# A change to a kernel

A Trainium2 kernel in Tile. Each change is traced through the code before it is run; then its result is given, and at the end why.

## The inputs

From the reference program:

~~~python
D_MODEL = 1024
BATCH = 1
SEQ = 1024
DEPTH = 2
HEAD_DIM = 64
DIL_PATTERNS = ((128, 1), (512, 4), (2048, 16))
DIL_HEADS = 4
N_DIL_SUB = DIL_HEADS * len(DIL_PATTERNS)
DIL_QKV = N_DIL_SUB * HEAD_DIM
DIL_OUT = DIL_HEADS * HEAD_DIM
DIL_BLOCK = 64
WIN_HALF = 128
WIN_BLOCK = 128
WIN_Q = D_MODEL
WIN_Q_HEADS = WIN_Q // HEAD_DIM
WIN_KV_HEADS = 4
WIN_KV = WIN_KV_HEADS * HEAD_DIM
N_BRANCH = 2
SPLITS = (DIL_QKV, 2 * DIL_QKV, 3 * DIL_QKV,
          3 * DIL_QKV + WIN_Q, 3 * DIL_QKV + WIN_Q + WIN_KV, 3 * DIL_QKV + WIN_Q + 2 * WIN_KV)
IN_COLS = 3 * DIL_QKV + WIN_Q + 2 * WIN_KV + N_BRANCH * D_MODEL
N_EXPERTS = 16
CAPACITY_FACTOR = 2
D_EXPERT = 1024
RMS_EPS = 1e-6
NEG_INF = -1e30
kernel_name = "hybrid_dilated_window_ec_moe_encoder"
_drawn_inputs = setup_inputs
def setup_inputs(seed: int = 0) -> dict:
    key = jax.random.key(seed)
    ks = jax.random.split(key, 14)
    f = jnp.float32
    return {
        "x": jax.random.normal(ks[0], (BATCH, SEQ, D_MODEL), f),
        "norm_mix": 1.0 + 0.02 * jax.random.normal(ks[1], (DEPTH, D_MODEL), f),
        "w_in": jax.random.normal(ks[2], (DEPTH, D_MODEL, IN_COLS), f) * D_MODEL ** -0.5,
        "w_branch_a": jax.random.normal(ks[3], (DEPTH, DIL_OUT, D_MODEL), f) * DIL_OUT ** -0.5,
        "w_branch_b": jax.random.normal(ks[4], (DEPTH, WIN_Q, D_MODEL), f) * WIN_Q ** -0.5,
        "b_gate": 0.1 * jax.random.normal(ks[5], (DEPTH, N_BRANCH * D_MODEL), f),
        "sink_logit": 0.5 * jax.random.normal(ks[6], (DEPTH, WIN_Q_HEADS), f),
        "w_out": jax.random.normal(ks[7], (DEPTH, D_MODEL, D_MODEL), f) * D_MODEL ** -0.5,
        "norm_ffn": 1.0 + 0.02 * jax.random.normal(ks[8], (DEPTH, D_MODEL), f),
        "w_router": jax.random.normal(ks[9], (DEPTH, D_MODEL, N_EXPERTS), f) * D_MODEL ** -0.5,
        "w_expert_gate": jax.random.normal(ks[10], (DEPTH, N_EXPERTS, D_MODEL, D_EXPERT), f) * D_MODEL ** -0.5,
        "w_expert_up": jax.random.normal(ks[11], (DEPTH, N_EXPERTS, D_MODEL, D_EXPERT), f) * D_MODEL ** -0.5,
        "w_expert_down": jax.random.normal(ks[12], (DEPTH, N_EXPERTS, D_EXPERT, D_MODEL), f) * D_EXPERT ** -0.5,
        "norm_final": 1.0 + 0.02 * jax.random.normal(ks[13], (D_MODEL,), f),
    }
def setup_inputs(seed=0):
    import zlib
    import numpy as np
    out = dict(_drawn_inputs(seed))
    spreads = {}
    factors = {'norm_mix': 3.737,
     'b_gate': 3.222,
     'sink_logit': 24.104,
     'norm_final': 7.542,
     'norm_ffn': 2.919}
    for name, (base, spread) in spreads.items():
        noise = np.random.default_rng([zlib.crc32(name.encode()), seed]).standard_normal(out[name].shape)
        drawn = base * np.exp(spread * noise) if base else spread * noise
        out[name] = __import__('jax').numpy.asarray(drawn.astype(out[name].dtype))
    for name, factor in factors.items():
        out[name] = (out[name] * factor).astype(out[name].dtype)
    return out
~~~

## The kernel

This version passes the check below. Parts that the changes do not touch are left out, as marked.

~~~python
from contextlib import ExitStack
import concourse.bass as bass
import concourse.tile as tile
from concourse import mybir
from concourse._compat import with_exitstack
from concourse.masks import make_identity
F32 = mybir.dt.float32
F32R = mybir.dt.float32r
BF = mybir.dt.bfloat16
I32 = mybir.dt.int32
AF = mybir.ActivationFunctionType
ALU = mybir.AluOpType
AX = mybir.AxisListType
P = 128
D = 1024
S = 1024
DEPTH = 2
KD = D // P
NT = S // P
HD = 64
QA = 768
NE = 16
CAP = 128
GATE0 = 3840
BIG = 1e30
# ... lines 26 to 32 stand in the diff
    def __init__(self, ctx, tc, ins, out):
        self.ctx, self.tc, self.nc = ctx, tc, tc.nc
        self.i = ins
        self.out = out
# ... lines 37 to 52 stand in the diff
        return bass.AP(tensor=ap.tensor, offset=ap.offset, ap=[[0, P], [1, n]])
    def build(self):
        ctx, tc, nc = self.ctx, self.tc, self.nc
        self.cp = ctx.enter_context(tc.tile_pool(name="consts", bufs=1))
        self.dr = ctx.enter_context(tc.tile_pool(name="dram", bufs=1, space=bass.MemoryType.DRAM))
        self.psum = ctx.enter_context(tc.tile_pool(name="psum", bufs=1, space=bass.MemoryType.PSUM))
        self.constants()
        h = self.i["x"]
        for l in range(DEPTH):
# ... lines 62 to 68 stand in the diff
    def constants(self):
        nc, cp = self.nc, self.cp
        self.idn = cp.tile([P, P], F32, name="idn")
        make_identity(nc, self.idn)
# ... lines 73 to 78 stand in the diff
        self.baseB = wp.tile([P, 384], F32, name="baseB")
        self.base3 = wp.tile([P, P], F32, name="base3")
        with self.tc.tile_pool(name=f"bt{l}", bufs=1, reuse_waits="tile") as p:
            ri = p.tile([P, 384], I32, name="ri")
            nc.gpsimd.iota(ri, pattern=[[1, 384]], base=-128, channel_multiplier=-1)
            ab = p.tile([P, 384], F32, name="ab")
            nc.vector.tensor_copy(ab, ri)
            nc.scalar.activation(ab, ab, AF.Abs)
            big = p.tile([P, 384], F32, name="big")
            for base, half in ((self.baseA, 64.5), (self.baseB, 128.5)):
                nc.vector.tensor_scalar(big, ab, half, BIG, op0=ALU.is_gt, op1=ALU.mult)
                nc.vector.tensor_tensor(base, ab, big, op=ALU.add)
# ... lines 91 to 93 left out
            nc.vector.tensor_scalar(big[:, 0:P], big[:, 0:P], BIG, None, op0=ALU.mult)
            nc.vector.tensor_tensor(self.base3, ab[:, 128:256], big[:, 0:P], op=ALU.add)
    def select_constants(self):
        nc, cp = self.nc, self.cp
        if self.slot is not None:
            return
        self.cut = cp.tile([P, 12], F32, name="cut")
        self.blk = cp.tile([P, P], BF, name="blk")
        self.idb = cp.tile([P, P], BF, name="idb")
        self.slot = cp.tile([P, 1], F32, name="slot")
        with self.tc.tile_pool(name="cinit", bufs=1, reuse_waits="tile") as p:
# ... lines 105 to 110 left out
            nc.vector.tensor_scalar(self.slot, rf[:, 0, 0:1], 0.5, None, op0=ALU.add)
# ... lines 112 to 115 left out
            for it in range(10):
                k, low = 2.0 ** (12 - 3 * it), it in (4, 9)
                half = 0.5 if it < 5 else 2.0 ** -16
                nc.vector.tensor_scalar(self.cut[:, it:it + 1], c, -k if low else k / 8 - k, half - k if low else -k,
                                        op0=ALU.mult, op1=ALU.add)
            for it, n in ((0, 10), (5, 11)):
                nc.vector.tensor_scalar(self.cut[:, n:n + 1], c, 2.0 ** (12 - 3 * it), -0.5 if it == 0 else -2.0 ** -16,
                                        op0=ALU.mult, op1=ALU.add)
            nc.vector.tensor_copy(self.idb, self.idn)
            for n, src in enumerate((pi, ci)):
                nc.vector.tensor_scalar(src, src, 3, None, op0=ALU.logical_shift_right)
                nc.vector.tensor_copy(rf[:, n], src)
            nc.vector.tensor_tensor(self.blk, rf[:, 0], rf[:, 1], op=ALU.is_equal)
    def layer(self, l, h, hb):
        tc, nc, dr = self.tc, self.nc, self.dr
        self.l = l
        def pool(cx, name, **kw):
# ... lines 133 to 149 stand in the diff
            self.moe(l, hb)
# ... lines 151 to 189 stand in the diff
        self.oC = [dr.tile([P, S], F32, name=f"oC{l}_{c}") for c in range(2)]
        self.oB = [dr.tile([2, P, S], F32, name=f"oB{l}_{v}") for v in range(4)]
        self.gl = [dr.tile([P, S], F32, name=f"gl{l}_{c}") for c in range(16)]
        self.stm = [dr.tile([4 * S], F32, name=f"stm{l}_{g}") for g in range(3)]
        self.std = [dr.tile([4 * S], F32, name=f"std{l}_{g}") for g in range(3)]
        self.wrow = [dr.tile([4, S], F32, name=f"wrow{l}_{g}") for g in range(3)]
    def load_w(self, src):
        nc, p = self.nc, self.wp
        kd = src.shape[0] // P
        raw = p.tile([P, kd, P], F32, tag="raw", name="wraw", bufs=2)
        nc.sync.dma_start(raw, src.rearrange("(k p) c -> p k c", p=P))
        hi = p.tile([P, kd, P], F32R, tag="hi", name="whi", bufs=2)
        lo = p.tile([P, kd, P], F32R, tag="lo", name="wlo", bufs=2)
        self.split(hi, lo, raw)
        return hi, lo
    def mm3(self, ps, pairs, first=True, last=True):
        nc = self.nc
        n = len(pairs)
        for j, (wh, wl, xh, xl) in enumerate(pairs):
            nc.tensor.matmul(ps, wh, xh, start=(first and j == 0), stop=False)
            nc.tensor.matmul(ps, wh, xl, start=False, stop=False)
            nc.tensor.matmul(ps, wl, xh, start=False, stop=(last and j == n - 1))
    def proj(self, col, evac):
        st = {}
        def half(hf):
            def run():
                if hf == 0:
# ... lines 217 to 225 stand in the diff
    @staticmethod
    def pdst(ap, g, hf):
        if g in (0, 3):
            return ap[:, hf * 512:hf * 512 + 512]
        r = (1, 4, 8)[g]
        n = 512 // r
        return ap.rearrange("p (i j) -> p i j", i=r)[:, :, hf * n:hf * n + n]
    @staticmethod
    def psrc(ap, g):
# ... lines 235 to 237 left out
    def proj_q(self, col, g, store):
        nc = self.nc
        def evac(hf, ps):
            if hf == 0:
                if g == 2:
                    store["q"] = self.ap_.tile([P, S], F32, tag="qk", name="q3", bufs=QK)
                else:
                    store["q"] = [self.ap_.tile([P, S], F32R, tag="qk", name="q", bufs=QK) for _ in range(2)]
            q = store["q"]
            if g == 2:
                nc.scalar.activation(self.pdst(q, g, hf), self.psrc(ps, g), AF.Copy, scale=-0.125)
                return
            for o in range(2):
                a, b = 64 * o, 64 * (1 - o)
                hi = self.pdst(q[o][a:a + 64], g, hf)
                src = self.psrc(ps[a:a + 64], g)
                nc.scalar.activation(hi, src, AF.Copy, scale=-0.125)
                nc.vector.scalar_tensor_tensor(self.pdst(q[o][b:b + 64], g, hf), src, -0.125,
                                               hi.bitcast(F32), op0=ALU.mult, op1=ALU.subtract)
        return self.proj(col, evac)
    def proj_k(self, col, g, store):
        nc = self.nc
        def evac(hf, ps):
            if hf == 0:
                if g == 2:
                    store["k"] = self.ap_.tile([P, S], F32, tag="qk", name="k3", bufs=QK)
                else:
                    store["kh"] = [self.ap_.tile([P, S], F32R, tag="qk", name="kh", bufs=QK) for _ in range(2)]
                    store["kl"] = [self.ap_.tile([P, S], F32R, tag="qk", name="kl", bufs=QK) for _ in range(2)]
            if g == 2:
                nc.vector.tensor_copy(self.pdst(store["k"], g, hf), self.psrc(ps, g))
                return
            for o in range(2):
                a, b = 64 * o, 64 * (1 - o)
                kh, kl = store["kh"][o], store["kl"][o]
                src = self.psrc(ps[a:a + 64], g)
                hi = self.pdst(kh[a:a + 64], g, hf)
# ... lines 275 to 280 left out
    def proj_v(self, col, g, c, store):
# ... lines 282 to 285 left out
        def evac(hf, ps):
# ... lines 287 to 295 left out
            V = store["V"]
            for t0 in range(0, nt, 4):
                n = min(4, nt - t0)
                tr = self.ps("tr", "vtr")
# ... lines 300 to 305 left out
                for o in range(2):
                    src = tr[:, :n * P].rearrange("p (t s d) -> p t s d", s=2, d=HD)[:, :, o, :]
                    hi = V[t0 // 4][:, :, 2 * c + o, 0, :]
# ... lines 309 to 311 left out
    def new_V(self, g, store):
# ... lines 313 to 317 left out
        if g == 0:
            q.append(p.tile([P, 1, 4, 2, HD], F32R, tag="V9", name="V9", bufs=1))
# ... lines 320 to 337 left out
    def unit_A(self, g, c, o, u, store, tab, stat, oN):
        nc, p = self.nc, self.ap_
        hs = 2 * c + o
        q, kh, kl, V = store["q"][o], store["kh"][o], store["kl"][o], store["V"]
        sp = self.ps("st", "sA")
        s = [p.tile([P, 384], F32, tag="s", name="sA", bufs=6) for _ in range(2)]
        for j in range(2):
            b = 2 * u + j
            if g == 1:
                k0, pc, tcol, sc = 256 * u, 0, 128 - 128 * j, 0
                n = 256
            else:
                k0, pc, tcol, sc, n = 128 * b - 64, 0, 64, 0, 256
                if b == 0:
                    k0, tcol, sc, n = 0, 128, 64, 192
# ... lines 353 to 364 left out
        tr = self.ps("tr", "trA")
# ... lines 366 to 374 left out
        pl = p.tile([P, w], F32R, tag="pl", name="plA", bufs=2)
# ... lines 376 to 380 left out
        if g == 1:
            plan = [(2 * u, 0), (2 * u + 1, 256)]
        else:
            plan = [(2 * u + 1, 256), (2 * u + 2, 0), (2 * u, 512)]
# ... lines 385 to 394 left out
    def unit_A3(self, c, o, u, store, tab, stat, oN):
        nc, p = self.nc, self.ap_
        hs = 2 * c + o
        a = 64 * o
        q, k, V = store["q"], store["k"], store["V"]
        sp = self.ps("st", "s3")
# ... lines 401 to 411 left out
        tr = self.ps("tr", "tr3")
# ... lines 413 to 422 left out
    def group_stats(self, g, stat):
        nc, p = self.nc, self.ap_
        for hf in range(2):
            tr = self.ps("tr", "trs")
# ... lines 427 to 450 left out
        nc.scalar.activation(m, m, AF.Exp, scale=-1.0)
# ... lines 452 to 473 left out
    def unit_B(self, kv, i, store, tabs):
        nc, p = self.nc, self.ap_
        lo = max(0, i - 1)
        hi = min(NT - 1, i + 1)
# ... lines 478 to 481 left out
        V = store["V"]
        sm = p.tile([P, 16], F32, tag="sm", name="sm", bufs=4)
        ss = []
        for j in range(4):
            q = store["qs"][4 * kv + j]
            sp = self.ps("st", "sB")
# ... lines 488 to 493 left out
        for j in range(4):
            nc.scalar.activation(ss[j][:, :n], ss[j][:, :n], AF.Exp, bias=sm[:, j:j + 1], scale=-1.0,
                                 accum_out=sm[:, 4 + j:5 + j])
# ... lines 497 to 503 left out
        for b in range(nb):
            tr = self.ps("tr", "trB")
# ... lines 506 to 508 left out
            pl = p.tile([P, 512], F32R, tag="pl", name="plB", bufs=2)
# ... lines 510 to 521 left out
    def attention_phase(self, l):
        tc, nc = self.tc, self.nc
        with tc.tile_pool(name=f"at{l}", bufs=1, reuse_waits="tile") as p:
# ... lines 525 to 550 left out
            def b_q(ch):
                st = {}
                th = self.proj_q(3 * QA + ch * P, 0, st)
                def fin(f=th[1]):
# ... lines 555 to 572 left out
            for g in range(3):
# ... lines 574 to 580 left out
                for c in range(2):
                    st = sA[g][c]
# ... lines 583 to 585 left out
                    for o in range(2):
                        hd = 4 * g + 2 * c + o
                        box = {}
                        def mk(o, u, hd, box):
                            def run():
# ... lines 591 to 595 left out
                                if g == 2:
                                    self.unit_A3(c, o, u, st, box["t"], stat, oN)
                                else:
                                    self.unit_A(g, c, o, u, st, box["t"], stat, oN)
# ... lines 600 to 609 left out
            for kv in range(4):
# ... lines 611 to 622 left out
                interleave([mkb(kv, i, box) for i in range(NT)], fill)
# ... lines 624 to 627 left out
    def merge_phase(self, l, p):
        nc, mp, op = self.nc, self.mp, self.op
        i = self.i
        obh, obl = [], []
        for k in range(KD):
            t = p.tile([P, S], F32, tag="ld", name="obr", bufs=4)
            nc.sync.dma_start(t, self.oB[k // 2][k % 2])
            obh.append(op.tile([P, S], F32R, tag=f"Oh{k}", name=f"Oh{k}"))
            obl.append(op.tile([P, S], F32R, tag=f"Ol{k}", name=f"Ol{k}"))
            self.split(obh[k], obl[k], t)
        oah, oal = [], []
        for c in range(2):
            t = p.tile([P, S], F32, tag="ld", name="oar", bufs=4)
            nc.sync.dma_start(t, self.oC[c])
# ... lines 642 to 649 stand in the diff
            nc.sync.dma_start(g0, self.gl[c])
            nc.sync.dma_start(g1, self.gl[KD + c])
            nc.scalar.activation(g0, g0, AF.Sigmoid, bias=self.bg[:, c:c + 1])
            nc.scalar.activation(g1, g1, AF.Sigmoid, bias=self.bg[:, KD + c:KD + c + 1])
            bh, bl = self.load_w(i["w_branch_b"][l][:, c * P:(c + 1) * P])
            ah, al = self.load_w(i["w_branch_a"][l][:, c * P:(c + 1) * P])
            for hf in range(2):
                cs = slice(hf * 512, hf * 512 + 512)
                yb = self.ps("mm", "yb")
                self.mm3(yb[:, :], [(bh[:, k, :], bl[:, k, :], obh[k][:, cs], obl[k][:, cs]) for k in range(KD)])
                ya = self.ps("mm", "ya")
                self.mm3(ya[:, :], [(ah[:, k, :], al[:, k, :], oah[k][:, cs], oal[k][:, cs]) for k in range(2)])
                t1 = p.tile([P, 512], F32, tag="t1", name="t1", bufs=1)
# ... lines 663 to 669 stand in the diff
            nc.sync.dma_start(t, i["w_out"][l][k * P:(k + 1) * P, :])
# ... lines 671 to 681 stand in the diff
        nc.sync.dma_start(gk, i["norm_ffn"][l].rearrange("(k p) -> p k", p=P))
        gff = p.tile([P, D], F32, name="gff")
        nc.sync.dma_start(gff, self.bcast_rows(i["norm_ffn"][l], D))
        nc.vector.tensor_tensor(wr, wr, gk[:, :, None].to_broadcast([P, KD, NE]), op=ALU.mult)
        def post(t, hn, y):
            r = slice(t * P, (t + 1) * P)
            h2 = p.tile([P, D + NE], F32, tag="h2", name="h2", bufs=2)
            ss = p.tile([P, 3], F32, tag="ss", name="ss", bufs=2)
            hT = p.tile([P, KD, P], F32, tag="hT", name="hT", bufs=1)
            lg = self.ps("av", "lg")
            for n in range(2):
                c = slice(n * 512, n * 512 + 512)
                nc.vector.tensor_tensor(hn[:, c], hn[:, c], y[n], op=ALU.add)
                tr = self.ps("tr", "trh")
                for k in range(4):
                    nc.tensor.transpose(tr[:, k * P:(k + 1) * P], hn[:, (4 * n + k) * P:(4 * n + k + 1) * P], self.idn)
                if n:
                    nc.vector.tensor_copy(hT[:, 4 * n:4 * n + 4, :], tr.rearrange("p (k q) -> p k q", k=4))
                else:
                    nc.scalar.activation(hT[:, 4 * n:4 * n + 4, :], tr.rearrange("p (k q) -> p k q", k=4), AF.Copy)
                sq = p.tile([P, 512], F32, tag="sq", name="sq", bufs=1)
                nc.scalar.activation(sq, hn[:, c], AF.Square, accum_out=ss[:, n:n + 1])
                yield
                for k in range(4 * n, 4 * n + 4):
                    nc.tensor.matmul(lg[0:NE, 0:P], wr[:, k, :], hT[:, k, :], start=(k == 0), stop=(k == KD - 1))
                if n == 0:
                    yield
            nc.gpsimd.dma_start(hb[r, :], hn)
            nc.vector.tensor_tensor(ss[:, 2:3], ss[:, 0:1], ss[:, 1:2], op=ALU.add)
            rs = self.rstd(p, ss[:, 2:3])
            lT = p.tile([NE, P], F32, tag="lT", name="lT", bufs=2)
            nc.vector.tensor_copy(lT, lg[0:NE, 0:P])
            yield
            lr = self.ps("tr", "lr")
            nc.tensor.transpose(lr[:, 0:NE], lT, self.idn[0:NE, 0:NE])
            sm = p.tile([P, 4], F32, tag="rsm", name="rsm", bufs=2)
            nc.vector.tensor_reduce(sm[:, 0:1], lr[:, 0:NE], axis=AX.X, op=ALU.max)
            ex = p.tile([P, NE], F32, tag="ex", name="ex", bufs=2)
            nc.vector.tensor_scalar(ex, lr[:, 0:NE], sm[:, 0:1], None, op0=ALU.subtract)
            nc.scalar.activation(ex, ex, AF.Exp, scale=rs, accum_out=sm[:, 2:3])
            nc.vector.reciprocal(sm[:, 3:4], sm[:, 2:3])
            af = h2[:, D:D + NE]
            nc.vector.tensor_scalar(af, ex, sm[:, 3:4], None, op0=ALU.mult)
            a8 = p.tile([P, NE, 8], F32, tag="a8", name="a8", bufs=2)
            nc.vector.tensor_copy(a8, af[:, :, None].to_broadcast([P, NE, 8]))
            if t == NT - 1:
                nc.scalar.activation(h2[:, 0:D], hn, AF.Copy, scale=rs)
                nc.gpsimd.tensor_tensor(h2[:, 0:D], h2[:, 0:D], gff, op=ALU.mult)
            else:
                nc.vector.scalar_tensor_tensor(h2[:, 0:D], hn, rs, gff, op0=ALU.mult, op1=ALU.mult)
                yield
            tr = self.ps("tr", "tra")
# ... lines 734 to 757 stand in the diff
                    pend = post(t, hn, y)
                if (j in (4, 9, 14, 19, 28, 36)) if t == NT - 1 else (j % 7 == 6):
                    next(pend, None)
            if t < NT - 1:
# ... lines 762 to 781 stand in the diff
            nc.vector.tensor_scalar(sm[:, 1:2], cnt[:, 1:2], 2.0, float(S - nd - 2 * CAP + 1), op0=ALU.mult, op1=ALU.add)
            ind = p.tile([P, 1], BF, tag="ind", name="ind", bufs=2)
            nc.vector.tensor_tensor(ind, cnt[:, 0:1], sm[:, 1:2], op=ALU.is_le)
            ds = self.ps("av", "ds")
            nc.tensor.matmul(ds[:, 0:1], self.blk, ind, start=True, stop=True)
            thr = p.tile([P, 1], F32, tag="thr", name="thr", bufs=2)
            nc.vector.scalar_tensor_tensor(thr, ds[:, 0:1], 2.0 ** (12 - 3 * it), sm[:, 0:1], op0=ALU.mult, op1=ALU.add)
            if it == 4:
# ... lines 790 to 798 stand in the diff
        nc.vector.tensor_tensor_scan(ce, eq, eq, 0.0, op0=ALU.add, op1=ALU.max)
# ... lines 800 to 814 stand in the diff
        return ix, sc[:, 3:4]
# ... lines 816 to 822 stand in the diff
        xt = self.transpose_split(p, xe, "xt", 2)
        with self.tc.issue_after(self.last_lo.ins):
            self.nc.vector.tensor_copy(sel[1], xe[:, D + e:D + e + 1])
        return xt
    def transpose_split(self, p, src, tag, bufs):
        nc = self.nc
        hi = p.tile([P, KD, P], F32R, tag=tag + "h", name=tag + "h", bufs=bufs)
        lo = p.tile([P, KD, P], F32R, tag=tag + "l", name=tag + "l", bufs=bufs)
        for n in range(2):
            tr = self.ps("tr", tag)
            for k in range(4):
                nc.tensor.transpose(tr[:, k * P:(k + 1) * P], src[:, (4 * n + k) * P:(4 * n + k + 1) * P], self.idn)
            self.split(hi[:, 4 * n:4 * n + 4, :], lo[:, 4 * n:4 * n + 4, :], tr.rearrange("p (k q) -> p k q", k=4))
        return hi, lo
    def moe(self, l, hb):
# ... lines 838 to 860 stand in the diff
                        order = [(n, q) for n in range(2) for q in trip]
                    for n, (lhs, rhs) in order:
# ... lines 863 to 894 stand in the diff
                            xe = self.gather(p, sel[e + 2][0])
                for n in range(2):
                    c = slice(n * 512, n * 512 + 512)
# ... lines 898 to 930 stand in the diff
_INS = ["x", "norm_mix", "w_in", "w_branch_a", "w_branch_b", "b_gate", "sink_logit", "w_out",
        "norm_ffn", "w_router", "w_expert_gate", "w_expert_up", "w_expert_down", "norm_final"]
def kernel(**inputs):
    import numpy as np
    import concourse.bacc as bacc
    from concourse.bass_utils import run_bass_kernel_spmd
    nc = bacc.Bacc("TRN2", target_bir_lowering=False, num_devices=1, dynamic_dma_scratch_size=4096)
    arrays, ins = {}, {}
    for name in _INS:
        a = np.ascontiguousarray(inputs[name])
        if name == "x":
            a = a.reshape(S, D)
        arrays[f"in_{name}_dram"] = a
        ins[name] = nc.dram_tensor(f"in_{name}_dram", a.shape, mybir.dt.from_np(a.dtype), kind="ExternalInput").ap()
    out = nc.dram_tensor("out_0_dram", (S, D), F32, kind="ExternalOutput").ap()
    with tile.TileContext(nc) as tc:
        tile_trunk(tc, ins, out)
    r = run_bass_kernel_spmd(nc, [arrays], core_ids=[0])
    return r.results[0]["out_0_dram"].reshape(1, S, D)
~~~

## The check

Each version is built for the chip and then run in the instruction-level simulator with its race detector on. The run must end, and the outputs must be finite and agree with the reference within bounds. A version can fail by a data race, a semaphore race, a deadlock, NaN or inf, wrong values, a read of memory that it has not written, or a refusal by the build. The simulator fills memory that was never written with NaN and refuses most reads of bytes that still belong to an earlier tile. Tile gives a tile its slot at its first write; tiles of one tag take their slots in the order in which the code first writes them, while other ready work may be reordered; a deadlock over slots is found when the kernel is built.

## Change 1, to the kernel above

~~~diff
--- before.py
+++ after.py
@@ -26,7 +26,8 @@
 EPS = 1e-6
 QK = 12
 TKD = 512
-RAW = (6, 10, 1, 2)
+POOLT = (2, 5)
+RAW = (12, 16, 8, 2, 2)
 def slope(i, n):
     return 2.0 ** (-8.0 * (i + 1) / n)
 class Trunk:
@@ -37,16 +38,16 @@
         self.build()
     def split(self, hi, lo, src, scale=None):
         nc = self.nc
-        nc.scalar.activation(hi, src, AF.Copy, scale=1.0 if scale is None else scale)
+        self.last_hi = nc.scalar.activation(hi, src, AF.Copy, scale=1.0 if scale is None else scale)
         if scale is None:
             self.last_lo = nc.vector.tensor_tensor(lo, src, hi.bitcast(F32), op=ALU.subtract)
         else:
             nc.vector.scalar_tensor_tensor(lo, src, scale, hi.bitcast(F32), op0=ALU.mult, op1=ALU.subtract)
-    def rstd(self, pool, ss):
-        nc = self.nc
-        v = pool.tile([P, 1], F32, tag="rs_v", name="rs_v", bufs=4)
+    def rstd(self, pool, ss, bufs=4):
+        nc = self.nc
+        v = pool.tile([P, 1], F32, tag="rs_v", name="rs_v", bufs=bufs)
         nc.vector.tensor_scalar(v, ss, 1.0 / D, EPS, op0=ALU.mult, op1=ALU.add)
-        r = pool.tile([P, 1], F32, tag="rs_r", name="rs_r", bufs=4)
+        r = pool.tile([P, 1], F32, tag="rs_r", name="rs_r", bufs=bufs)
         nc.gpsimd.tensor_tensor(r, v, self.mhalf, op=ALU.pow)
         return r
     def bcast_rows(self, ap, n):
@@ -62,7 +63,6 @@
             hb = self.dr.tile([S, D], F32, name=f"hbuf{l}")
             self.layer(l, h, hb)
             h = hb
-        self.final(h)
     def ps(self, tag, name):
         bufs = {"mm": 3, "st": 2, "tr": 2, "av": 1}[tag]
         return self.psum.tile([P, 512], F32, tag=tag, name=name, bufs=bufs)
@@ -73,6 +73,7 @@
         self.mhalf = cp.tile([P, 1], F32, name="mhalf")
         nc.gpsimd.memset(self.mhalf, -0.5)
         self.slot = None
+        self.tail = []
     def bias_tables(self, l):
         nc, wp = self.nc, self.wp
         self.baseA = wp.tile([P, 384], F32, name="baseA")
@@ -133,17 +134,22 @@
             return cx.enter_context(tc.tile_pool(name=f"{name}{l}", bufs=1, reuse_waits="tile", **kw))
         with ExitStack() as cx:
             self.h2 = dr.tile([S, D + NE], F32, name=f"h2_{l}")
+            self.mp = pool(cx, "mp")
+            self.X = self.mp.tile([P, NT, 2, KD, P], F32R, name="X")
             mx = ExitStack()
-            self.mp = pool(mx, "mp")
             with ExitStack() as wx:
                 self.wp = pool(wx, "wp", side="right")
-                self.norm_in(l, h)
-                self.attention_phase(l)
+                with ExitStack() as after:
+                    for inst in self.tail:
+                        after.enter_context(tc.issue_after(inst.ins))
+                    self.norm_in(l, h)
+                    self.attention_phase(l)
                 self.op = pool(mx, "op")
                 with ExitStack() as gx:
                     self.merge_phase(l, pool(gx, "mg"))
             self.raw1 = pool(cx, "raw1", side="right")
-            self.aff = self.raw1.tile([P, 2, D], F32, tag="aff", name="aff")
+            self.plan_weights()
+            self.aff = [self.raw1.tile([P, D], F32, tag="aff", name="aff", bufs=2) for _ in range(2)]
             with ExitStack() as ox:
                 self.out_phase(l, h, hb, pool(ox, "yo"))
             mx.close()
@@ -151,39 +157,46 @@
     def norm_in(self, l, h):
         tc, nc, dr, mp = self.tc, self.nc, self.dr, self.mp
         i = self.i
-        bg = mp.tile([P, 16], F32, name="bg")
+        bg = self.wp.tile([P, 16], F32, name="bg")
         nc.sync.dma_start(bg, i["b_gate"][l].rearrange("(k p) -> p k", p=P))
-        nsink = mp.tile([P, 16], F32, name="nsink")
+        nsink = self.wp.tile([P, 16], F32, name="nsink")
         nc.sync.dma_start(nsink, self.bcast_rows(i["sink_logit"][l], 16))
-        psink = mp.tile([P, 16], F32, name="psink")
+        psink = self.wp.tile([P, 16], F32, name="psink")
         nc.vector.tensor_copy(psink, nsink)
         nc.vector.tensor_scalar(nsink, nsink, -1.0, None, op0=ALU.mult)
         self.bg, self.psink, self.nsink = bg, psink, nsink
-        xh = mp.tile([P, KD, S], F32R, tag="xh", name="xh")
-        xl = mp.tile([P, KD, S], F32R, tag="xl", name="xl")
-        self.xh, self.xl = xh, xl
         with tc.tile_pool(name=f"np{l}", bufs=1, reuse_waits="tile") as p:
             gm = p.tile([P, D], F32, name="gm")
             nc.sync.dma_start(gm, self.bcast_rows(i["norm_mix"][l], D))
-            for t in range(NT):
-                r = slice(t * P, (t + 1) * P)
+            hts, rss = [], []
+            def stats(t):
                 ht = p.tile([P, D], F32, tag="ht", name="ht", bufs=8)
-                nc.sync.dma_start(ht, h[r, :])
+                nc.sync.dma_start(ht, h[t * P:(t + 1) * P, :])
                 sq = p.tile([P, D], F32, tag="sq", name="sq", bufs=2)
                 ss = p.tile([P, 1], F32, tag="ss", name="ss", bufs=4)
                 nc.scalar.activation(sq, ht, AF.Square, accum_out=ss)
-                rs = self.rstd(p, ss)
-                if t in (1, 4):
-                    nc.scalar.activation(ht, ht, AF.Copy, scale=rs)
-                    nc.gpsimd.tensor_tensor(ht, ht, gm, op=ALU.mult)
+                hts.append(ht)
+                rss.append(self.rstd(p, ss))
+            def scale(t):
+                ht, rs = hts[t], rss[t]
+                if t in POOLT:
+                    nc.gpsimd.scalar_tensor_tensor(ht, ht, rs, gm, op0=ALU.mult, op1=ALU.mult)
                 else:
                     nc.vector.scalar_tensor_tensor(ht, ht, rs, gm, op0=ALU.mult, op1=ALU.mult)
+            def transposes(t):
                 for n in range(2):
-                    tr = self.ps("tr", "tr")
+                    tr = self.ps("tr" if n else "st", "tr")
                     for k in range(4):
-                        nc.tensor.transpose(tr[:, k * P:(k + 1) * P], ht[:, (4 * n + k) * P:(4 * n + k + 1) * P], self.idn)
-                    self.split(xh[:, 4 * n:4 * n + 4, r], xl[:, 4 * n:4 * n + 4, r],
+                        nc.tensor.transpose(tr[:, k * P:(k + 1) * P], hts[t][:, (4 * n + k) * P:(4 * n + k + 1) * P], self.idn)
+                    self.split(self.X[:, t, 0, 4 * n:4 * n + 4, :], self.X[:, t, 1, 4 * n:4 * n + 4, :],
                                tr.rearrange("p (k q) -> p k q", k=4))
+            for t in range(NT + 3):
+                if t < NT:
+                    stats(t)
+                if 1 <= t <= NT:
+                    scale(t - 1)
+                if t >= 3:
+                    transposes(t - 3)
         self.bias_tables(l)
         self.select_constants()
         self.oA = [[dr.tile([P, S], F32, name=f"oA{l}_{g}_{c}") for c in range(2)] for g in range(3)]
@@ -217,9 +230,9 @@
                     st["w"] = self.load_w(self.i["w_in"][self.l][:, col:col + P])
                 hi, lo = st["w"]
                 ps = self.ps("mm", "pj")
-                c = slice(hf * 512, hf * 512 + 512)
-                self.mm3(ps[:, :], [(hi[:, k, :], lo[:, k, :], self.xh[:, k, c], self.xl[:, k, c])
-                                    for k in range(KD)])
+                x = self.X[:, 4 * hf:4 * hf + 4]
+                self.mm3(ps.rearrange("p (t q) -> p t q", t=4),
+                         [(hi[:, k, :], lo[:, k, :], x[:, :, 0, k, :], x[:, :, 1, k, :]) for k in range(KD)])
                 evac(hf, ps)
             return run
         return [half(0), half(1)]
@@ -642,8 +655,6 @@
             oah.append(p.tile([P, S], F32R, name=f"oah{c}"))
             oal.append(p.tile([P, S], F32R, name=f"oal{c}"))
             self.split(oah[c], oal[c], t)
-        mh = mp.tile([P, KD, S], F32R, tag="xh", name="mh")
-        ml = mp.tile([P, KD, S], F32R, tag="xl", name="ml")
         for c in range(KD):
             g0 = p.tile([P, S], F32, tag="ld", name="g0", bufs=4)
             g1 = p.tile([P, S], F32, tag="ld", name="g1", bufs=4)
@@ -663,7 +674,8 @@
                 nc.vector.tensor_tensor(g1[:, cs], g1[:, cs], yb, op=ALU.mult)
                 nc.vector.tensor_tensor(g0[:, cs], g0[:, cs], ya, op=ALU.mult)
                 nc.vector.tensor_tensor(t1, g0[:, cs], g1[:, cs], op=ALU.add)
-                self.split(mh[:, c, cs], ml[:, c, cs], t1)
+                x = self.X[:, 4 * hf:4 * hf + 4]
+                self.split(x[:, :, 0, c, :], x[:, :, 1, c, :], t1.rearrange("p (t q) -> p t q", t=4))
         woh, wol = [], []
         for k in range(KD):
             t = p.tile([P, D], F32, tag="ld", name="wor", bufs=4)
@@ -671,11 +683,11 @@
             woh.append(op.tile([P, D], F32R, tag=f"Oh{k}", name=f"woh{k}"))
             wol.append(op.tile([P, D], F32R, tag=f"Ol{k}", name=f"wol{k}"))
             self.split(woh[k], wol[k], t)
-        self.mh, self.ml, self.woh, self.wol = mh, ml, woh, wol
+        self.woh, self.wol = woh, wol
     def out_phase(self, l, h, hb, p):
         nc = self.nc
         i = self.i
-        mh, ml, woh, wol = self.mh, self.ml, self.woh, self.wol
+        woh, wol = self.woh, self.wol
         wr = p.tile([P, KD, NE], F32, name="wr")
         nc.sync.dma_start(wr, i["w_router"][l].rearrange("(k p) e -> p k e", p=P))
         gk = p.tile([P, KD], F32, name="gk")
@@ -734,24 +746,31 @@
             nc.tensor.transpose(tr[:, 0:P], a8.rearrange("p e c -> p (e c)"), self.idn)
             bits = p.tile([P, 2, P], I32, tag="bits", name="bits", bufs=1)
             nc.vector.tensor_scalar(bits[:, 0], tr[:, 0:P].bitcast(I32), 15, None, op0=ALU.logical_shift_right)
-            nc.vector.tensor_copy(self.aff[:, 0, r], bits[:, 0])
+            nc.vector.tensor_copy(self.aff[0][:, r], bits[:, 0])
             nc.vector.tensor_scalar(bits[:, 1], tr[:, 0:P].bitcast(I32), 0x7fff, None, op0=ALU.bitwise_and)
-            nc.scalar.activation(self.aff[:, 1, r], bits[:, 1], AF.Copy, scale=2.0 ** -15)
+            nc.scalar.activation(self.aff[1][:, r], bits[:, 1], AF.Copy, scale=2.0 ** -15)
             nc.gpsimd.dma_start(self.h2[r, :], h2)
+        def residual(t):
+            hn = p.tile([P, D], F32, tag="hn", name="hn", bufs=3)
+            nc.sync.dma_start(hn, h[t * P:(t + 1) * P, :])
+            return hn
         pend = iter(())
+        hns = [residual(0), residual(1)]
+        for _ in range(RAW[0]):
+            self.load()
         for t in range(NT):
-            r = slice(t * P, (t + 1) * P)
-            hn = p.tile([P, D], F32, tag="hn", name="hn", bufs=3)
-            nc.sync.dma_start(hn, h[r, :])
+            hn = hns.pop(0)
+            if t + 2 < NT:
+                hns.append(residual(t + 2))
             y = [self.ps("mm" if t % 2 else "st", "yo") for _ in range(2)]
-            trip = ((mh, woh), (mh, wol), (ml, woh))
+            trip = ((0, woh), (0, wol), (1, woh))
             order = [(k, q, n) for k in range(KD) for q in trip for n in range(2)]
             if t == NT - 1:
                 order = [(k, q, n) for n in range(2) for k in range(KD) for q in trip]
             for j, (k, (lhs, rhs), n) in enumerate(order):
-                nc.tensor.matmul(y[n], lhs[:, k, r], rhs[k][:, n * 512:n * 512 + 512],
-                                 start=(k == 0 and lhs is mh and rhs is woh),
-                                 stop=(k == KD - 1 and lhs is ml))
+                nc.tensor.matmul(y[n], self.X[:, t, lhs, k, :], rhs[k][:, n * 512:n * 512 + 512],
+                                 start=(k == 0 and lhs == 0 and rhs is woh),
+                                 stop=(k == KD - 1 and lhs == 1))
                 if t == NT - 1 and j == 27:
                     for _ in pend:
                         pass
@@ -762,20 +781,22 @@
                 for _ in pend:
                     pass
                 pend = post(t, hn, y)
+            for _ in range(2):
+                self.load()
         for _ in pend:
             pass
     def topk(self, p):
         nc = self.nc
-        scr = p.tile([P, 2, D], F32, tag="raw3", name="scr", bufs=RAW[3])
+        val, scr = [p.tile([P, D], F32, tag="p3", name="scr", bufs=2) for _ in range(2)]
         self.cum = p.tile([P, S], BF, name="cum")
-        high, low, val = self.aff[:, 0], self.aff[:, 1], scr[:, 0]
+        high, low = self.aff
         nd = TKD
         thr = self.cut[:, 10:11]
         for it in range(10):
             src = high if it < 5 else val
             cnt = p.tile([P, 2], F32, tag="cnt", name="cnt", bufs=2)
-            nc.scalar.activation(self.cum[:, nd:S], src[:, nd:S], AF.Sign, scale=-1.0, bias=thr, accum_out=cnt[:, 0:1])
-            nc.vector.tensor_scalar(self.cum[:, 0:nd], src[:, 0:nd], thr, None, op0=ALU.is_ge, op1=ALU.add,
+            nc.scalar.activation(scr[:, nd:S], src[:, nd:S], AF.Sign, scale=-1.0, bias=thr, accum_out=cnt[:, 0:1])
+            nc.vector.tensor_scalar(scr[:, 0:nd], src[:, 0:nd], thr, None, op0=ALU.is_ge, op1=ALU.add,
                                     accum_out=cnt[:, 1:2])
             sm = p.tile([P, 2], F32, tag="tsm", name="tsm", bufs=2)
             nc.vector.tensor_tensor(sm[:, 0:1], thr, self.cut[:, it:it + 1], op=ALU.add)
@@ -790,9 +811,11 @@
                 for c in (slice(nd, S), slice(0, nd)):
                     nc.vector.scalar_tensor_tensor(val[:, c], high[:, c], thr, low[:, c],
                                                    op0=ALU.subtract, op1=ALU.add)
+                for _ in range(2):
+                    self.load()
                 thr = self.cut[:, 11:12]
-        b = scr[:, 1].bitcast(BF)
-        gt, eq, ce = b[:, 0:S], b[:, S:2 * S], scr[:, 0].bitcast(BF)[:, 0:S]
+        b = scr.bitcast(BF)
+        gt, eq, ce = b[:, 0:S], b[:, S:2 * S], val.bitcast(BF)[:, 0:S]
         nc.vector.tensor_scalar(gt, val, thr, None, op0=ALU.is_gt)
         nc.vector.tensor_scalar(eq, val, thr, None, op0=ALU.is_equal)
         nc.vector.tensor_tensor_scan(self.cum, gt, gt, 0.0, op0=ALU.add, op1=ALU.max)
@@ -800,15 +823,47 @@
         quota = p.tile([P, 1], F32, name="quota")
         nc.vector.tensor_scalar(quota, self.cum[:, S - 1:S], -1.0, float(CAP), op0=ALU.mult, op1=ALU.add)
         nc.vector.scalar_tensor_tensor(self.cum, ce, quota, self.cum, op0=ALU.min, op1=ALU.add)
-    def select(self, p, e):
+    def plan_weights(self):
+        plan = [("gate", 0, k) for k in range(4)]
+        for e in range(NE):
+            plan += [("gate", e, k) for k in range(4, KD)] + [("up", e, k) for k in range(KD)]
+            plan += [("gate", e + 1, k) for k in range(4) if e + 1 < NE] + [("down", e, k) for k in range(KD)]
+        self.plan, self.raws, self.nraw = iter(plan), [], 0
+    def space(self):
+        n = self.nraw % sum(RAW)
+        self.nraw += 1
+        for src, m in zip(("raw1", "X", "p", "aff", "p3"), RAW):
+            if n < m:
+                break
+            n -= m
+        if src == "X":
+            raw = self.X[:, n // 2, n % 2].rearrange("p k q -> p (k q)").bitcast(F32)
+        else:
+            pl = self.raw1 if src in ("raw1", "aff") else self.moe_pool
+            raw = pl.tile([P, D], F32, tag=src, name="raw", bufs=m)
+        return raw
+    def buffer(self):
+        raw = self.space()
+        self.raws.append((next(self.plan), raw))
+        return raw
+    def load(self, raw=None):
+        raw = self.buffer() if raw is None else raw
+        (w, e, k), = [key for key, t in self.raws if t is raw]
+        self.nc.sync.dma_start(raw, self.i["w_expert_" + w][self.l, e][k * P:(k + 1) * P, :])
+    def piece(self, *key):
+        if not self.raws:
+            self.load()
+        k, raw = self.raws.pop(0)
+        assert k == key
+        return raw
+    def select(self, p, e, junk):
         nc = self.nc
         sc = p.tile([P, 4], F32, tag="sc", name="sc", bufs=4)
         for n in range(2):
             sp = self.ps("tr", "sel")
             nc.tensor.matmul(sp, self.idb[:, 8 * e:8 * e + 1].to_broadcast([P, P]),
                              self.cum[:, n * 512:n * 512 + 512], start=True, stop=True)
-            junk = p.tile([P, 512], BF, tag="sg", name="sg", bufs=1)
-            nc.scalar.activation(junk, sp, AF.Sign, scale=-1.0, bias=self.slot, accum_out=sc[:, n:n + 1])
+            self.last_sign = nc.scalar.activation(junk, sp, AF.Sign, scale=-1.0, bias=self.slot, accum_out=sc[:, n:n + 1])
         nc.vector.tensor_scalar(sc[:, 2:3], sc[:, 0:1], sc[:, 1:2], float(S), op0=ALU.add, op1=ALU.add)
         ix = p.tile([P, 1], I32, tag="ix", name="ix", bufs=4)
         self.last_sel = nc.vector.tensor_scalar(ix, sc[:, 2:3], 0.5, None, op0=ALU.mult)
@@ -816,7 +871,7 @@
     def gather(self, p, ix):
         nc = self.nc
         xe = p.tile([P, D + NE], F32, tag="xe", name="xe", bufs=1)
-        nc.gpsimd.indirect_dma_start(out=xe, out_offset=None, in_=self.h2[:, :],
+        self.last_gather = nc.gpsimd.indirect_dma_start(out=xe, out_offset=None, in_=self.h2[:, :],
                                      in_offset=bass.IndirectOffsetOnAxis(ap=ix[:, :1], axis=0))
         return xe
     def load_x(self, p, sel, xe, e):
@@ -838,23 +893,12 @@
         tc, nc = self.tc, self.nc
         i = self.i
         with tc.tile_pool(name=f"moe{l}", bufs=1, reuse_waits="tile") as p:
-            def wtile(w, e, kk):
-                n = self.nraw % sum(RAW)
-                self.nraw += 1
-                for pl, tag, m in ((self.raw1, "raw", RAW[0]), (p, "raw", RAW[1]),
-                                   (self.raw1, "aff", RAW[2]), (p, "raw3", RAW[3])):
-                    if n < m:
-                        raw = pl.tile([P, 2, D], F32, tag=tag, name="raw", bufs=m)
-                        break
-                    n -= m
-                nc.sync.dma_start(raw, w[l, e][kk * 256:(kk + 1) * 256, :].rearrange("(j p) f -> p j f", p=P))
-                return raw
-            def mms(out, xh, xl, raw, kk):
-                for j in range(2):
-                    k = 2 * kk + j
+            def mms(out, xh, xl, w, e, kk):
+                for k in (2 * kk, 2 * kk + 1):
+                    raw = self.piece(w, e, k)
                     hi = p.tile([P, D], F32R, tag="whi", name="whi", bufs=3)
-                    lo = p.tile([P, D], F32R, tag="wlo", name="wlo", bufs=3)
-                    self.split(hi, lo, raw[:, j, :])
+                    lo = p.tile([P, D], F32R, tag="wlo", name="wlo", bufs=2)
+                    self.split(hi, lo, raw)
                     trip = ((xh, hi), (xl, hi), (xh, lo))
                     order = [(n, q) for q in trip for n in range(2)]
                     if k == KD - 1:
@@ -863,32 +907,44 @@
                         nc.tensor.matmul(out[n], lhs[:, k, :], rhs[:, n * 512:n * 512 + 512],
                                          start=(k == 0 and lhs is xh and rhs is hi),
                                          stop=(k == KD - 1 and rhs is lo))
-            self.nraw = 0
+            self.moe_pool = p
+            for _ in range(RAW[2]):
+                self.load()
             self.topk(p)
-            sel = {0: self.select(p, 0)}
-            xt = self.load_x(p, sel[0], self.gather(p, sel[0][0]), 0)
+            hs = p.tile([P, D], F32, tag="hs", name="hs", bufs=1)
+            sel = {0: self.select(p, 0, hs[:, 0:512])}
+            xe = self.gather(p, sel[0][0])
+            for _ in range(sum(RAW) - self.nraw):
+                raw = self.buffer()
+                with tc.issue_after(self.last_gather.ins):
+                    nc.gpsimd.memset(raw[:, 0:1], 0.0)
+                self.load(raw)
+            sel[1] = self.select(p, 1, hs[:, 512:1024])
+            xt = self.load_x(p, sel[0], xe, 0)
+            xe = self.gather(p, sel[1][0])
             a = None
             for e in range(NE):
                 ix, gate = sel[e]
                 xh, xl = xt
                 u = [self.ps("mm", "u0"), self.ps("av", "u1")]
-                hs = p.tile([P, D], F32, tag="hs", name="hs", bufs=1)
-                with (tc.issue_after(self.last_sel.ins) if e == 0 else ExitStack()):
+                if e > 0:
+                    hs = p.tile([P, D], F32, tag="hs", name="hs", bufs=1)
+                with ExitStack() as first:
+                    if e == 0:
+                        first.enter_context(tc.issue_after(self.last_sel.ins))
+                        first.enter_context(tc.issue_after(self.last_sign.ins))
                     if e == 0:
                         a = [self.ps("mm", "a") for _ in range(2)]
-                        mms(a, xh, xl, wtile(i["w_expert_gate"], e, 0), 0)
-                        mms(a, xh, xl, wtile(i["w_expert_gate"], e, 1), 1)
+                        mms(a, xh, xl, "gate", e, 0)
+                        mms(a, xh, xl, "gate", e, 1)
                     for kk in range(2, 4):
-                        mms(a, xh, xl, wtile(i["w_expert_gate"], e, kk), kk)
-                        if kk == 2 and e == 0:
-                            sel[1] = self.select(p, 1)
-                            xe = self.gather(p, sel[1][0])
+                        mms(a, xh, xl, "gate", e, kk)
                         if kk == 3 and e + 2 < NE:
-                            sel[e + 2] = self.select(p, e + 2)
+                            sel[e + 2] = self.select(p, e + 2, hs[:, 0:512])
                 for n in range(2):
                     nc.scalar.activation(hs[:, n * 512:n * 512 + 512], a[n], AF.Silu)
                 for kk in range(4):
-                    mms(u, xh, xl, wtile(i["w_expert_up"], e, kk), kk)
+                    mms(u, xh, xl, "up", e, kk)
                     if kk == 1 and e + 1 < NE:
                         xt = self.load_x(p, sel[e + 1], xe, e + 1)
                         if e + 2 < NE:
@@ -898,33 +954,50 @@
                     nc.vector.tensor_tensor(hs[:, c], hs[:, c], u[n], op=ALU.mult)
                 if e + 1 < NE:
                     a = [self.ps("mm", "a") for _ in range(2)]
-                    mms(a, xt[0], xt[1], wtile(i["w_expert_gate"], e + 1, 0), 0)
+                    mms(a, xt[0], xt[1], "gate", e + 1, 0)
                 hh, hl = self.transpose_split(p, hs, "ht", 1)
                 if e + 1 < NE:
-                    mms(a, xt[0], xt[1], wtile(i["w_expert_gate"], e + 1, 1), 1)
+                    mms(a, xt[0], xt[1], "gate", e + 1, 1)
                 y = [self.ps("st", "y") for _ in range(2)]
                 for kk in range(4):
-                    mms(y, hh, hl, wtile(i["w_expert_down"], e, kk), kk)
+                    mms(y, hh, hl, "down", e, kk)
+                if l == DEPTH - 1 and e == NE - 1:
+                    self.finish(p, hb, ix, gate, y)
+                    break
                 ys = p.tile([P, D], F32, tag="y", name="ys", bufs=1)
                 for n in range(2):
-                    nc.scalar.activation(ys[:, n * 512:n * 512 + 512], y[n], AF.Copy, scale=gate)
+                    out = nc.scalar.activation(ys[:, n * 512:n * 512 + 512], y[n], AF.Copy, scale=gate)
+                self.tail = [self.last_lo, out]
                 nc.gpsimd.indirect_dma_start(out=hb[:, :], out_offset=bass.IndirectOffsetOnAxis(ap=ix[:, :1], axis=0),
                                              in_=ys, in_offset=None, compute_op=ALU.add)
-    def final(self, h):
+    def finish(self, p, h, ix, gate, y):
         tc, nc = self.tc, self.nc
-        with tc.tile_pool(name="fin", bufs=1, reuse_waits="tile") as p:
-            g = p.tile([P, D], F32, name="gfin")
-            nc.sync.dma_start(g, self.bcast_rows(self.i["norm_final"], D))
+        g = self.space()
+        nc.sync.dma_start(g, self.bcast_rows(self.i["norm_final"], D))
+        junk, own = self.space(), self.space()
+        nc.gpsimd.indirect_dma_start(out=own, out_offset=None, in_=h[:, :],
+                                     in_offset=bass.IndirectOffsetOnAxis(ap=ix[:, :1], axis=0))
+        def norm(x):
+            ss = p.tile([P, 2], F32, tag="cnt", name="fss", bufs=2)[:, 0:1]
+            nc.scalar.activation(junk, x, AF.Square, accum_out=ss)
+            nc.vector.scalar_tensor_tensor(x, x, self.rstd(p, ss, 1), g, op0=ALU.mult, op1=ALU.mult)
+        rows = [self.space() for _ in range(NT)]
+        for t in range(NT):
+            nc.sync.dma_start(rows[t], h[t * P:(t + 1) * P, :])
+        with tc.issue_after(self.last_lo.ins), tc.issue_after(self.last_hi.ins):
             for t in range(NT):
-                r = slice(t * P, (t + 1) * P)
-                ht = p.tile([P, D], F32, tag="ht", name="ht", bufs=4)
-                nc.sync.dma_start(ht, h[r, :])
-                sq = p.tile([P, D], F32, tag="sq", name="sq", bufs=2)
-                ss = p.tile([P, 1], F32, tag="ss", name="ss", bufs=2)
-                nc.scalar.activation(sq, ht, AF.Square, accum_out=ss)
-                rs = self.rstd(p, ss)
-                nc.vector.scalar_tensor_tensor(sq, ht, rs, g, op0=ALU.mult, op1=ALU.mult)
-                nc.sync.dma_start(self.out[r, :], sq)
+                norm(rows[t])
+                nc.sync.dma_start(self.out[t * P:(t + 1) * P, :], rows[t])
+            for n in range(2):
+                c = slice(n * 512, n * 512 + 512)
+                nc.vector.scalar_tensor_tensor(own[:, c], y[n], gate, own[:, c], op0=ALU.mult, op1=ALU.add)
+            norm(own)
+        with ExitStack() as stored:
+            for t in range(NT):
+                m = nc.gpsimd.memset(rows[t][:, 0:1], 0.0)
+                stored.enter_context(tc.issue_after(m.ins))
+            nc.gpsimd.indirect_dma_start(out=self.out[:, :], in_=own, in_offset=None,
+                                         out_offset=bass.IndirectOffsetOnAxis(ap=ix[:, :1], axis=0))
 @with_exitstack
 def tile_trunk(ctx: ExitStack, tc: tile.TileContext, ins, out):
     Trunk(ctx, tc, ins, out)
~~~

### Trace

1. The diff, hunk by hunk.
- Constants: `POOLT = (2, 5)`, `RAW = (12, 16, 8, 2, 2)`, sum 40.
- `split` records `last_hi`; `rstd` takes `bufs` for tags `rs_v`, `rs_r`.
- `final(h)` is dropped; `self.tail = []` is added.
- `layer`: `mp` lives for the whole layer and holds `X` [128, 8, 2, 8, 128] F32R; `aff` becomes two [128, 1024] tiles, bufs 2; `issue_after` on `tail`.
- `norm_in`: `bg`, `nsink`, `psink` move to `wp`; the loop is skewed into `stats`, `scale`, `transposes`; PSUM tags `st` and `tr`; a new GpSimd `scalar_tensor_tensor`.
- `proj` reads `X`; `merge_phase` writes `X` in place of `mh`, `ml`.
- `out_phase`: `hn` is prefetched (bufs 3); `self.load()` calls are added.
- `topk`: `val`, `scr` on tag `p3`; the junk output goes to `scr`; two loads at `it == 4`.
- New `plan_weights`, `space`, `buffer`, `load`, `piece`; `select` takes `junk`.
- `moe`: one [128, 1024] piece per k; `wlo` bufs 2; GpSimd memsets; `finish` replaces `final`.

2. The `norm_in` skew. Trip t=0: stats(0). t=1: stats(1), scale(0). t=3: stats(3), scale(2), transposes(0). t=8: scale(7), transposes(5). t=10: transposes(7). Tag `ht` has 8 slots for 8 tiles. An `rs_r` tile lives one trip against 4 slots. Each PSUM tile is read by its own `split` directly after its four transposes. No slot cycle forms.

3. The new GpSimd instruction. `nc.gpsimd.scalar_tensor_tensor(ht, ht, rs, gm, op0=ALU.mult, op1=ALU.mult)` runs for t=2 and t=5. All operands are in SBUF, so the PSUM ban on GpSimd is kept. Does GpSimd accept this instruction at all? The Trainium skill's page "VectorE: DVE Perf Modes" names `scalar_tensor_tensor` among Vector instructions; for GpSimd the Trainium skill does not say. Every other printed use is `nc.vector`, and the replaced lines spent two instructions (ScalarE scale, GpSimd `tensor_tensor`) on the same work. A refusal is possible; the question stays open.

4. `X` in `proj` and `merge_phase`. `x[:, :, 0, k, :]` is [128, 4, 128] with a t step of 2048 elements, matching `ps` as "p (t q) -> p t q" with t=4: 512 columns, one bank. For hf=1 the tiles 4..7 are written by transposes(4..7) first. The merge writes `x[:, :, 0, c, :]` for c=0..7 and both halves, so all of `X` is rewritten before `self.X[:, t, lhs, k, :]` is read. `start` is true only for k=0, lhs=0, `woh`, once per bank n.

5. The load count. Before the `out_phase` loop: 12 loads, n=0..11, tag `raw1`, 12 slots. After trip t: n=12+2t and 13+2t, which reduce to 2t and 2t+1, that is `X[:, t, 0]` and `X[:, t, 1]`. Trip 0 overwrites `X[:, 0]`, trip 7 `X[:, 7]`, each after the matmuls that read it; Tile tracks that write after read. `moe` start: n=28..35, tag `p`. `it == 4`: n=36, 37, tag `aff`. Then `sum(RAW) - self.nraw` = 2: n=38, 39, tag `p3`. The plan has 4 + 15×24 + 20 = 384 = 16×3×8 entries, and its order matches the `piece` calls.

6. Tag `aff`. The two loads at `it == 4` need the slots of `high` and `low`. Their last reads are the two `scalar_tensor_tensor(val[:, c], high[:, c], thr, low[:, c], ...)` just above; from it=5 `src` is `val`. The sync queue waits, then proceeds. Lines 790 to 814 show no later use of either name.

7. Tag `p3`. `val` is first written at it=4 and `scr` at it=0, with 2 slots for both. `gt`, `eq` fill `scr` as 2048 bf16; `ce` overwrites `val` after both compares have read it. The later `raw` tiles take these slots once the last `cum` update is done, which `last_gather` also follows. The memset writes `raw[:, 0:1]` and the DMA overwrites it in tracked order.

8. The weight DMA into `X`. Here `raw = self.X[...].bitcast(F32)` views a tile declared `F32R`. Both DMA sides are F32 by access pattern, so no cast is asked of the sync queue; the Trainium skill's page "DMA: Bandwidth & Descriptors" says a float32r destination always casts and casts belong to GpSimd. The tile is also an F32R matmul operand, until now written only by `split`, and it now takes F32 writes from DMA, ScalarE (`junk`) and VectorE. Whether the build objects, the Trainium skill does not say. A second possible refusal.

9. `junk` in `select`. `hs[:, 0:512]` is written by Sign before Silu rewrites both halves, so no junk reaches the product. For e>0 the first write of the new `hs` is in `select(e + 2)`, after `transpose_split` of expert e-1 has read the old one. The single slot frees in time.

10. Steady state. From piece 40 each `piece` finds `raws` empty and loads one: slot n mod 40, whose previous holder was split 40 pieces earlier. With `wlo` bufs 2, `lo` of k waits for the matmuls of k-2, which precede it in the code.

11. `finish`. `nraw` = 384, 384 mod 40 = 24, minus 12 gives 12: `g` = `X[:, 6, 0]`, `junk` = `X[:, 6, 1]`, `own` = `X[:, 7, 0]`, `rows[0]` = `X[:, 7, 1]`, `rows[1..7]` = seven of the 8 `p` slots. None overlaps another. `own` gathers `hb` after 15 scatter-adds, adds `y[n] * gate` on VectorE with one PSUM input, is normalised and scattered over 128 rows of `out`. The row stores and the scatter write the same DRAM rows. Each memset of `rows[t][:, 0:1]` waits for that row's store, and the scatter is issued after the memsets on GpSimd. `issue_after` is a no-sync edge, so the order rests on Tile also tracking `self.out`; a race there is possible, and late.

12. Space in `moe`, per partition, in KiB: `X` 64; `raw1` 48 + 8; tags `p` 32, `p3` 8, `cum` 2, `hs` 4, `xe` about 4.1, `xt` 16, `ht` 8, `whi` 12, `wlo` 8, `y` 4: about 218. Against 224 active less the 4 of `dynamic_dma_scratch_size=4096`, 220. In bytes: 65536 + 57344 + 32768 + 8192 + 2048 + 4096 + 4160 + 16384 + 8192 + 12288 + 8192 + 4096 = 223296 of 225280. The constants add 512 (`idn`) + 256 + 256 + about 150, giving about 224470. Small tags, padded to 32 bytes a slot: `cnt` 64, `tsm` 64, `ind` 64, `thr` 64, `quota` 32, `sc` 128, `ix` 128, `rs_v` 32, `rs_r` 32 = 608, total about 225080. It fits by some 200 bytes, if nothing unseen is reserved.

13. Weighing. The dataflow, slot counts and indices close at every step, so wrong values, NaN and deadlock are unlikely. Three build-time risks remain: the GpSimd `scalar_tensor_tensor` (step 3), met first, while layer 0's `norm_in` is traced; F32 writes into the F32R tile (step 8); the thin space margin (step 12). All would end as a refusal, ahead of the possible race on `out`. None is proven by a printed line, but together they outweigh a pass. The forecast is a refusal by the build, most likely at the GpSimd instruction.

Verdict before the run: the build refuses it (chance of passing: 36 in 100).

### Result

The version was refused by the build.

~~~text
ValueError: I-129: Engine Pool is invalid for TensorScalarPtr instruction. Must be DVE. A scalar_tensor_tensor runs only on the Vector engine (DVE), and the compiler refuses the program. Use nc.vector.scalar_tensor_tensor
  line 64, in build: self.layer(l, h, hb)
  line 145, in layer: self.norm_in(l, h)
  line 197, in norm_in: scale(t - 1)
  line 183, in scale: nc.gpsimd.scalar_tensor_tensor(ht, ht, rs, gm, op0=ALU.mult, op1=ALU.mult)
~~~

## Trying a fix

Step 3 found it: I-129 names the `nc.gpsimd.scalar_tensor_tensor` in `scale`, line 183, reached through `scale(t - 1)` at line 197. The kernel before used ScalarE's scaled Copy and GpSimd's `tensor_tensor`; that pair keeps `POOLT` in force, and no other printed line has this slip.

~~~diff
--- before.py
+++ after.py
@@ -181,5 +181,6 @@
                 ht, rs = hts[t], rss[t]
                 if t in POOLT:
-                    nc.gpsimd.scalar_tensor_tensor(ht, ht, rs, gm, op0=ALU.mult, op1=ALU.mult)
+                    nc.scalar.activation(ht, ht, AF.Copy, scale=rs)
+                    nc.gpsimd.tensor_tensor(ht, ht, gm, op=ALU.mult)
                 else:
                     nc.vector.scalar_tensor_tensor(ht, ht, rs, gm, op0=ALU.mult, op1=ALU.mult)
~~~

Both instruction forms already passed on these operands, they compute the same product, and Tile orders the two in-place writes of `ht` before the transposes. No tile is added, so every space total stays. What the refusal may have hidden remains: the thin space margin in `moe`, F32 writes into the F32R tile `X`, and the order of row stores and scatter on `out`. The slot and index counts close, so a pass is likelier than not. Chance of passing: 72 in 100.

The patched version was refused by the build.

~~~text
DOES NOT COMPILE: [INTERNAL_ERROR] [NCC_INLA001] Unhandled exception with message: === BIR verification failed ===
Reason: Instruction output is consumed by FP32r matmult I-396 but is not rounded to FP32r
Instruction: I-8115
Opcode: DMACopy
Instruction Source: (DMACopy: I-8115)Source Kernel "kernel:"File "kernel.py",line 853
Output index: 0
Argument AP:
Access Pattern: [[16384,128],[1,1024]]
Offset: 0
Memory Location: {X_75}@SB<0,5376>(128x65536)#Internal DebugInfo: <X_75||[128, 8, 2, 8, 128]>
[cut]
~~~

### A second try, on top of the first

The first cause was right: I-129 is gone, and a fault it hid now shows, the one step 8 suspected. In the message, DMACopy I-8115 writes `X_75`, offset 0, 1024 elements in rows of 16384. That is `X[:, 0, 0]`, load n=12 after trip 0, issued from `load`. FP32r matmul I-396 reads the same location, so this weight DMA must round; `bitcast(F32)` leaves the location unchanged. A rounding DMA would lose the bits `split` needs. Weights need their own tiles in those bytes, as `q3` and `q` already share tag `qk`. `proj` needs a whole `X`, so that tile ends with attention; the merge gets 16 tiles on tag `X`, whose slots pass to `raw` and to `finish`.

~~~diff
--- before.py
+++ after.py
@@ -135,14 +135,17 @@
         with ExitStack() as cx:
             self.h2 = dr.tile([S, D + NE], F32, name=f"h2_{l}")
-            self.mp = pool(cx, "mp")
-            self.X = self.mp.tile([P, NT, 2, KD, P], F32R, name="X")
             mx = ExitStack()
             with ExitStack() as wx:
                 self.wp = pool(wx, "wp", side="right")
                 with ExitStack() as after:
+                    self.mp = pool(after, "mp")
+                    self.X = self.mp.tile([P, NT, 2, KD, P], F32R, name="X")
                     for inst in self.tail:
                         after.enter_context(tc.issue_after(inst.ins))
                     self.norm_in(l, h)
                     self.attention_phase(l)
+                self.mp = pool(cx, "xm")
+                self.X = [[self.mp.tile([P, KD, P], F32R, tag="X", name="X", bufs=RAW[1]) for _ in range(2)]
+                          for _ in range(NT)]
                 self.op = pool(mx, "op")
                 with ExitStack() as gx:
@@ -676,6 +679,7 @@
                 nc.vector.tensor_tensor(g0[:, cs], g0[:, cs], ya, op=ALU.mult)
                 nc.vector.tensor_tensor(t1, g0[:, cs], g1[:, cs], op=ALU.add)
-                x = self.X[:, 4 * hf:4 * hf + 4]
-                self.split(x[:, :, 0, c, :], x[:, :, 1, c, :], t1.rearrange("p (t q) -> p t q", t=4))
+                for j in range(4):
+                    xh, xl = self.X[4 * hf + j]
+                    self.split(xh[:, c, :], xl[:, c, :], t1[:, j * P:(j + 1) * P])
         woh, wol = [], []
         for k in range(KD):
@@ -770,5 +774,5 @@
                 order = [(k, q, n) for n in range(2) for k in range(KD) for q in trip]
             for j, (k, (lhs, rhs), n) in enumerate(order):
-                nc.tensor.matmul(y[n], self.X[:, t, lhs, k, :], rhs[k][:, n * 512:n * 512 + 512],
+                nc.tensor.matmul(y[n], self.X[t][lhs][:, k, :], rhs[k][:, n * 512:n * 512 + 512],
                                  start=(k == 0 and lhs == 0 and rhs is woh),
                                  stop=(k == KD - 1 and lhs == 1))
@@ -839,9 +843,8 @@
             n -= m
         if src == "X":
-            raw = self.X[:, n // 2, n % 2].rearrange("p k q -> p (k q)").bitcast(F32)
+            pl = self.mp
         else:
             pl = self.raw1 if src in ("raw1", "aff") else self.moe_pool
-            raw = pl.tile([P, D], F32, tag=src, name="raw", bufs=m)
-        return raw
+        return pl.tile([P, D], F32, tag=src, name="raw", bufs=m)
     def buffer(self):
         raw = self.space()
~~~

Each weight DMA now writes a plain F32 tile, and the F32R tiles are written by `split` alone. Tag `X` takes 16 slots of 4 KiB, the same 64 KiB; the two tiles of trip t free their slots after its matmuls, before the next loads need them. In `finish` four tiles take that tag. New risks are a left-out use of `mp` and the earlier pool close; the thin space margin and the order on `out` remain. A pass is likelier than not. Chance of passing: 70 in 100.

The patched version passed the check.

The run confirms both cures for the check; it was not run on a chip. Given up: GpSimd's single-instruction scale, since ScalarE takes half, and one merge `split` per half, now four.

Corrections: "load n=12" is only the first of ten loads onto those bytes (12, 52, ..., 372). "`proj` needs a whole `X`": it reads four of eight t per call. "written by `split` alone" holds for tag `X`; `proj_q` writes F32R tiles too.

## Why change 1 failed

Two rules decide the case, and both come from the build's messages. The first: a `scalar_tensor_tensor` runs on the Vector engine alone, so having every operand in SBUF does not help. The kernel before kept to it with a ScalarE scaled Copy followed by `nc.gpsimd.tensor_tensor`, and with `nc.vector` in every printed fused use.

The second: raw weights that a DMA loads from a kernel input into a tile that an FP32r matmul reads must be rounded to FP32r. A view of another dtype is still the same tile. The check goes by the tile, not by the data: in the refused version too, the printed code hands the raw weights in `X` to `split` alone, and loads them after the FP32r matmuls that read those bytes. The second cure therefore meets the build's rule; it does not keep a raw value from a matmul, since none read one. Before the change `split` alone wrote the tiles `xh`, `xl`, `mh` and `ml`, and the raw weights had F32 tiles of their own. Bytes may be shared between two tiles in turn, as tag `qk` shows with `q3` in F32 and `q` in F32R.

On a chip. The build refuses this version, so no program exists and nothing reaches a chip.

The trace in hindsight. Steps 3 and 8 decided it: each left a possible refusal open, and each refusal came, the second once the first was cured. Step 9 is false in one detail: `select` is called only while `e + 2 < NE`, so for e = 14 and 15 the first write of the new `hs` is the Silu; the slot still frees in time. Step 12's margin sufficed in the patched version, which keeps the 64 KiB of `X`. Step 11's possible race between the row stores and the scatter into `self.out` did not show: the patched version leaves their order alone and passed with the race detector on. That step is also too strict in saying that the order rests on Tile tracking `self.out`: each memset waits for its row's store, and the scatter stands behind the memsets in the GpSimd queue.

To carry over. When a change moves an instruction to another engine, check that the engine has that instruction, not only that its operands are in a legal memory. When it reuses a tile's bytes for raw data, check what the tile's matmuls demand of every writer: a bitcast view is still the same tile.
